# A change to a kernel

A Trainium2 kernel in raw Bass. Each change is traced through the code before it is run; then its result is given, and at the end why.

## The inputs

From the reference program:

~~~python
D_MODEL = 1024
BATCH = 1
SEQ = 256
DEPTH = 2
M_HEADS = 4
M_HEAD_DIM = 256
M_WIDTH = M_HEADS * M_HEAD_DIM
M_CHUNK = 128
CONV_WIDTH = 5
ATT_SLOTS = 8
ATT_HEAD_DIM = 64
ATT_PATTERNS = ((128, 1), (512, 4), (2048, 16))
N_PATTERNS = 3
ATT_HEADS = ATT_SLOTS * N_PATTERNS
ATT_WIDTH = ATT_HEADS * ATT_HEAD_DIM
ATT_OUT = ATT_SLOTS * ATT_HEAD_DIM
D_FF = -(-8 * D_MODEL // (3 * 256)) * 256
DN_ALPHA = (2 * DEPTH) ** 0.25
DN_BETA = (8 * DEPTH) ** -0.25
LN_EPS = 1e-5
NEG = -1e30
IN_SECTIONS = (2 * M_WIDTH, M_WIDTH, M_WIDTH, 4 * M_HEADS, 3 * ATT_WIDTH, 2 * D_MODEL)
N_IN = sum(IN_SECTIONS)
CTX_LEN = 256
GRID_W = 64
N_MIXERS = 4
MLP_HIDDEN = 4 * D_MODEL
N_MOD = 6
NORM_EPS = 1e-6
NEG_INF = -1e30
ATTN_HEADS = 16
ATTN_KV_HEADS = 4
ATTN_GROUP = ATTN_HEADS // ATTN_KV_HEADS
HEAD_DIM = D_MODEL // ATTN_HEADS
WINDOW = 128
ATTN_BLOCK = 128
ROPE_BASE = 10000.0
ROPE_AXIS_DIM = HEAD_DIM // 2
ROPE_FREQS = ROPE_AXIS_DIM // 2
GLA_HEADS = 4
GLA_VAL_DIM = D_MODEL
def setup_inputs(seed=0):
    out = dict(first_inputs(seed))
    for name, value in second_inputs(seed + 1).items():
        if name != "x":
            out[name + "_2"] = value
    return out
def setup_inputs(seed=0):
    import zlib
    import numpy as np
    out = dict(_drawn_inputs(seed))
    spreads = {}
    factors = {'conv_w': 5.326,
     'conv_b': 58.199,
     'gn_w': 8.0,
     'b_ada': 5.21,
     'g_pre_mix_2': 4.575,
     'g_post_mix_2': 6.206,
     'g_pre_mlp_2': 6.005,
     'g_post_mlp_2': 6.824,
     'attn_sink_2': 8.0,
     'gla_gate_bias_2': 3.632,
     'gla_g_norm_2': 40.021}
    for name, (base, spread) in spreads.items():
        noise = np.random.default_rng([zlib.crc32(name.encode()), seed]).standard_normal(out[name].shape)
        drawn = base * np.exp(spread * noise) if base else spread * noise
        out[name] = jnp.asarray(drawn.astype(out[name].dtype))
    for name, factor in factors.items():
        out[name] = (out[name] * factor).astype(out[name].dtype)
    return out
~~~

## The kernel

This version passes the check below. Parts that the changes do not touch are left out, as marked.

~~~python
import concourse.bass as bass
import concourse.mybir as mybir
import numpy as np
from contextlib import ExitStack
F32 = mybir.dt.float32
ALU = mybir.AluOpType
ACT = mybir.ActivationFunctionType
AX = mybir.AxisListType
P = 128
D = 1024
KD = D // P
T = 256
NT = T // P
DEPTH = 2
PW = 512
# ... lines 16 to 28 left out
COL_V = 2 * M_WIDTH
COL_O = COL_V + M_WIDTH
COL_GATE = COL_O + M_WIDTH
COL_A = COL_GATE + 4 * M_HEADS
# ... lines 33 to 39 stand in the diff
ADA_SLOTS = 2
ADA_LATER = [8 + i for i in range(16)]
ADA_EARLY = (4, 8)
START_ORDER = [0, 4, 1, 5, 2, 6, 3, 7]
WIDE = KH * PW
HEADS_PER_ADA = 4
ADA_TAIL = list(range(20, 24))
ADA_NEXT = list(range(8))
# ... lines 48 to 59 left out
    for half in range(2):
# ... lines 61 to 65 left out
G_HEADS, G_DK, G_DV, G_CHUNK, G_TAU = 4, 128, 256, 64, 16.0
MLP = 4 * D
MT = MLP // P
# ... lines 69 to 75 left out
def half_panels():
    return [(l, w, k0 + h, min(KH, k - h), c0, cols) for l, w, k0, k, c0, cols in PANELS for h in range(0, k, KH)]
def second_constants():
# ... lines 79 to 91 left out
    attn = [rot, np.cos(ang), np.sin(ang), band]
    k, q = i[:, None], i[None, :]
    same = (k // G_CHUNK) == (q // G_CHUNK)
    gla = [same & (k <= q), (k // G_CHUNK) < (q // G_CHUNK), same & (k >= q), (k // G_CHUNK) > (q // G_CHUNK)]
# ... lines 96 to 102 left out
def first_constants():
# ... lines 104 to 114 left out
    for tt in range(NT):
        rows = tc[tt * P:tt * P + P]
        for g, (win, dil) in enumerate(PATTERNS):
# ... lines 118 to 125 left out
def memory(sizes):
    at, out = 0, {}
    for name, n in sizes:
        out[name] = at
        at += n
# ... lines 131 to 137 stand in the diff
                   ("STAT", 32), ("GATE", 288), ("UT", KD * T), ("QK", 16 * T), ("SIG", KD * T), ("AQ", 12 * T),
                   ("AK", 12 * T), ("VM", NT * M_WIDTH), ("VA", NT * A_WIDTH), ("WORK", 12 * T)])
M2, ARENA2 = memory([("X", 4 * D), ("SM2", 384), ("UT2", KD * 2 * T), ("GT2", 32 * 2 * T + 320)])
M2 = {k: v + M["H"] for k, v in M2.items()}
ARENA = max(ARENA, ARENA2 + M["H"])
STAGES = [*(f"layer {l}" for l in range(DEPTH)), "attn", "gla"]
def minis(n):
    return [(h, s) for h in range(M_HEADS) for s, lag in ((3, 5), (2, 4), (1, 3), (0, 1)) if n == 2 * h + lag]
class Progress:
    phase = ""
    def __init__(self, engine, marks):
        self.engine, self.marks, self.count, self.phase_now = engine, marks, 0, ""
    def step(self, name=None):
        self.count += 1
        if name is not None:
            self.marks[Progress.phase, self.engine, name] = self.count
        return 1
    def drained(self, key):
        if key is None:
            return self.step()
        self.marks[Progress.phase, "drainer", key] = self.engine
        return self.step(key + " drained")
    def at(self, name):
        return self.marks.get((Progress.phase, self.engine, name), 1)
    def start(self, phase):
        self.over()
        Progress.phase, self.count, self.phase_now = phase, 0, phase
# ... lines 165 to 169 left out
def program(nc, a, out, marks):
    with ExitStack() as ctx:
# ... lines 172 to 176 left out
        rows1_in, rows2_in = sem("rows1_in"), sem("rows2_in")
        panel_in = [sem(f"panel{i}_in") for i in range(RING)]
        panels_free = sem("panels_free")
        ada_in = [sem(f"ada{i}_in") for i in range(ADA_SLOTS)]
        start_in = [sem(f"start{q}_in") for q in ADA_NEXT]
# ... lines 182 to 187 left out
        PE, AC, DV = (Progress(n, marks) for n in ("pe", "act", "dve"))
        def area(start, *shape):
            n = int(np.prod(shape))
            v = arena[:, start:start + n]
            if len(shape) == 1:
                return v
            names = "abcd"[:len(shape)]
            return v.rearrange(f"p ({' '.join(names)}) -> p {' '.join(names)}", **dict(zip(names, shape)))
        ring = area(M["RING"], RING, KH, PW)
# ... lines 197 to 208 left out
        H = area(M["H"], NT, D)
# ... lines 210 to 259 left out
        dg_next = area(M["CST"] + 6 * P + 2 * T, 4, P)
# ... lines 261 to 266 left out
        X = area(M2["X"], 4, D)
        sm = M2["SM2"]
        sink8 = area(sm, HEADS)
        ssq = area(sm + 16, 2, 4)
# ... lines 271 to 278 left out
        UT2 = area(M2["UT2"], KD, 2 * T)
        G0 = M2["GT2"]
# ... lines 281 to 308 left out
        def aux(at):
            return area(at, D), area(at + D, 4, P), area(at + D + 4 * P, 2, PW), area(at + 2 * D + 4 * P, D)
        def flat2(x):
            return x.rearrange("p a b -> p (a b)")
        def start_panel(q):
            n = START_ORDER.index(q)
            if n == 0:
                return area(M["CROW"] + CK, 2, CK)
            return area(M["QK"] + (n - 1) * 2 * CK if n < 6 else M["VA"] + (n - 6) * 2 * CK, 2, CK)
        def slot(n, k, cols):
            if cols == WIDE:
                return ring[:, n % RING, :, :].rearrange("p a b -> p (a b)").unsqueeze(1)
            return ring[:, n % RING, :k, :cols]
        def half_source(job, q):
            return a["w_ada"][job, q * HP:q * HP + HP, :].rearrange("(c p) k -> p c k", p=P)
        def settled(engine, stage):
# ... lines 325 to 332 stand in the diff
        @block.tensor
        def _(pe):
            st = {"next": 0, "tenant": {}, "held": set(), "panel": 0, "free": 0}
            def open_tile(key):
                b = st["next"]
                while b in st["held"]:
                    b = (b + 1) % 8
                st["next"] = (b + 1) % 8
                if b in st["tenant"]:
                    drained(*st["tenant"][b])
                st["tenant"][b] = key, Progress.phase
                marks[Progress.phase, "bank", key] = b
                return banks[b]
            def mm(out, lhsT, rhs, start=True, stop=True, done=None, t=False):
                if t:
                    ins = nc.tensor.transpose(out, lhsT, rhs)
                else:
                    ins = nc.tensor.matmul(out, lhsT, rhs, start=start, stop=stop)
                if done:
                    ins.then_inc(pe_done, PE.step(done + " full"))
                elif st["free"]:
                    ins.then_inc(panels_free, st["free"])
                    st["free"] = 0
            def panel(k=KD):
                w = []
                for h in range(0, k, KH):
                    n = st["panel"]
                    st["panel"] += 1
                    pe.wait_ge(panel_in[n % RING], 16 * (n // RING + 1))
                    w += [ring[:, n % RING, i, :] for i in range(min(KH, k - h))]
                return w
            def wide():
                n = st["panel"]
                st["panel"] += 1
                pe.wait_ge(panel_in[n % RING], 16 * (n // RING + 1))
                return ring[:, n % RING, :, :].rearrange("p a b -> p (a b)")
            def release(w):
                st["free"] += -(-len(w) // KH)
            def drained(key, stage=None):
                stage = stage or Progress.phase
                who = marks.get((stage, "drainer", key))
                if who == "act":
                    pe.wait_ge(act_of[stage], AC.of(stage, key + " drained"))
                if who == "dve":
                    pe.wait_ge(dve_of[stage], DV.of(stage, key + " drained"))
# ... lines 378 to 437 left out
            for l in range(DEPTH):
                PE.start(f"layer {l}")
                stage = f"layer {l}"
# ... lines 441 to 447 left out
                tiles = []
# ... lines 449 to 475 left out
                for p in range(4):
                    w = panel()
                    for n in range(2):
                        feature_tiles(f"QK {2 * p + n}", w, n, UT)
                        if p == 0 and n == 1:
# ... lines 481 to 483 left out
                            jobs = [[(upper, 0)], [(ones, 0), (upper, 1)], [(lower, 0), (ones, 1)], [(lower, 1)]]
# ... lines 485 to 507 left out
                def scores(u):
# ... lines 509 to 511 left out
                    for tt in range(NT):
                        keys = [f"SC {2 * u + e} {tt}" for e in range(2)]
                        tiles = [open_tile(k) for k in keys]
# ... lines 515 to 529 left out
                def values(u):
# ... lines 531 to 538 left out
                    steps = [(0, 0, 0, T), (0, 1, 0, T)] + [(g, tt, tt * P, P) for g in (1, 2) for tt in range(NT)]
# ... lines 540 to 601 left out
                for p in range(6):
                    w1, w3 = panel(), None
                    for n in range(2 if p < 5 else 1):
                        feature_tiles(f"W1 {j}", w1, n, UT)
                        w3 = w3 or panel()
# ... lines 607 to 610 left out
                for p in range(2):
                    keys = [f"W2 {p} {tt}" for tt in range(NT)]
                    tiles = [open_tile(k) for k in keys]
# ... lines 614 to 624 left out
                    if p == 0 and l == DEPTH - 1:
                        for j in range(4):
                            key = f"C {j}"
                            ps = open_tile(key)
                            pe.wait_ge(dve_done, DV.at("dg C"))
# ... lines 630 to 633 left out
            def normed_transposes(tag, dg, tiles_):
                per = 4 // tiles_
                for j in range(KD // per):
                    key = f"{tag} {j}"
                    ps = open_tile(key)
                    for e in range(per):
                        for tt in range(tiles_):
                            pe.wait_ge(dve_done, DV.at(f"dg {tag} {tt}"))
# ... lines 642 to 650 left out
            def mlp(tag, tiles_, extra):
                wide = tiles_ * P
                j = 0
                per = 4 // tiles_
                for p in range(MLP // PW):
                    w = panel()
                    for n in range(4 // per):
                        key = f"{tag} in {j}"
                        ps = open_tile(key)
                        for e in range(per):
                            for i in range(KD):
                                c = (n * per + e) * P
                                mm(ps[:, e * wide:e * wide + wide], w[i][:, c:c + P], UT2[:, i, :wide], start=(i == 0),
                                   stop=(i == KD - 1), done=key if e == per - 1 and i == KD - 1 else None)
                        extra(j)
                        j += 1
                    release(w)
                hid = GT2 if tiles_ == 4 else GT2n
                for p in range(2):
                    keys = [f"{tag} out {p} {tt}" for tt in range(tiles_)]
                    tiles = [open_tile(k) for k in keys]
                    for kg in range(MT // KD):
                        w = panel()
                        if p == 0 and kg == 0:
                            pe.wait_ge(act_done, AC.at(f"{tag} hidden"))
                        for tt in range(tiles_):
                            for i in range(KD):
                                k = KD * kg + i
# ... lines 679 to 684 stand in the diff
            def keys_values(key, w, t0):
                ps = open_tile("K" + key)
                for j in range(2):
                    for k in range(KD):
                        mm(ps[:, j * T:j * T + T], w[k][:, j * P:j * P + P], UT2[:, k, t0:t0 + T], start=(k == 0),
# ... lines 690 to 692 left out
                for e in range(2):
                    for k in range(KD):
                        mm(ps[:, e * T:e * T + T], UT2[:, k, t0 + e * P:t0 + e * P + P], w[k][:, T:2 * T], start=(k == 0),
                           stop=(k == KD - 1), done="V" + key if e and k == KD - 1 else None)
                yield
            w_kv = panel()
            pe.wait_ge(act_of[last], AC.of(last, "C 3 drained"))
            context = keys_values("C", w_kv, T)
            next(context)
            for tt in range(NT):
                pe.wait_ge(dve_done, DV.at(f"dg X {tt}"))
# ... lines 704 to 740 left out
            def scores(t):
                pe.wait_ge(dve_done, DV.at(f"rope {t}"))
                for tt in range(2):
                    keys = [f"SL {t} {e} {tt}" for e in range(2)]
                    tiles = [open_tile(k) for k in keys]
# ... lines 746 to 749 left out
                tiles = [open_tile(k) for k in keys]
# ... lines 751 to 819 left out
            w_o[1] = panel()
# ... lines 821 to 823 left out
            release(w_o[0])
            mixed(1, 0, range(7, 8), w_o[1])
            for tt in range(1, 4):
                mixed(1, tt, range(8), w_o[1])
            release(w_o[1])
            st["held"].clear()
# ... lines 830 to 840 stand in the diff
            normed_transposes("X", dg_next, 4)
            for j in range(8):
                drained(f"X {j}")
            def gz_(h):
# ... lines 845 to 850 left out
            for p in range(2):
                w = panel()
                for n in range(2):
                    feature_tiles(f"GG {2 * p + n}", w, n, UT2[:, :, :T])
# ... lines 855 to 951 left out
        def _(act):
            def func(out, x, f, **kw):
                return nc.scalar.activation(out, x, f, **kw)
# ... lines 955 to 1009 left out
            for l in range(DEPTH):
                AC.start(f"layer {l}")
                stage = f"layer {l}"
# ... lines 1013 to 1108 left out
                act.dma_start(rows[:, :, :].rearrange("p a b -> p (a b)"),
                              a["ln_mid"][l].partition_broadcast(P)).then_inc(rows2_in, 16)
# ... lines 1111 to 1135 left out
                if l == DEPTH - 1:
                    act.dma_start(area(M["CST"] + 2 * P, NC2), a["consts_attn"]).then_inc(par2_in, 16)
# ... lines 1138 to 1143 left out
                gate_row("g2", 1)
                if l == DEPTH - 1:
                    act.wait_ge(dve_done, DV.at("W3 10 drained"))
                    act.wait_ge(params_in, 16 + 32 * DEPTH)
# ... lines 1148 to 1152 left out
                    for tt in range(NT):
                        root_of("ln2", tt)
                else:
# ... lines 1156 to 1162 stand in the diff
                func(norm_places(at)[3][:, :PW], ps[:, :PW], ACT.Square, accum_out=ssq[:, half, tt:tt + 1]).then_inc(
                    act_done, AC.step())
            def x_root(tag, at, tt):
                act.wait_ge(act_done, AC.count)
                func(norm_places(at)[3], X[:, tt, :], ACT.Square, accum_out=xsq[:, tt:tt + 1]).then_inc(
                    act_done, AC.step())
# ... lines 1169 to 1175 stand in the diff
                func(aux1[:, :tiles_], ssq[:, 0, :tiles_], ACT.Identity, scale=1.0 / D, bias=RMS_EPS).then_inc(act_done, AC.step())
                for tt in range(tiles_):
                    squares(tag, at, tt, 1)
                    act.wait_ge(act_done, AC.count)
                    func(roots[:, 0, tt:tt + 1], ssq[:, 1, tt:tt + 1], ACT.Sqrt, scale=1.0 / D, bias=aux1[:, tt:tt + 1]).then_inc(
                        act_done, AC.step(f"{tag} root {tt}"))
                    if after:
                        act.wait_ge(dve_done, DV.at(f"{tag} x {tt}"))
                        x_root(after, at, tt)
            def modulated2(tag, j, tiles_, sec):
                act.wait_ge(pe_done, PE.at(f"{tag} {j} full"))
                ps = tile(f"{tag} {j}")
                if tiles_ == 4:
# ... lines 1189 to 1192 left out
                else:
                    for e in range(2):
                        ft = 2 * j + e
                        func(UT2[:, ft, :T], ps[:, e * T:e * T + T], ACT.Identity, scale=colX[:, 0, ft:ft + 1],
                            bias=adac[:, sec, ft:ft + 1]).then_inc(
                            act_done, AC.drained(f"{tag} {j}" if e else None))
            def mlp(tag, tiles_, extra):
                hid = GT2 if tiles_ == 4 else GT2n
                per = 4 // tiles_
                for j in range(MT // per):
                    act.wait_ge(pe_done, PE.at(f"{tag} in {j} full"))
                    ps = tile(f"{tag} in {j}")
                    x = hid[:, per * j:per * j + per, :].rearrange("p a b -> p (a b)")
                    func(x, ps[:, :], ACT.Relu).then_inc(act_done, AC.drained(f"{tag} in {j}"))
# ... lines 1207 to 1212 stand in the diff
            for tt in range(NT):
                act.wait_ge(dve_of[last], DV.of(last, f"x {tt}"))
                act.wait_ge(act_done, AC.count)
                func(csq, H[:, tt, :], ACT.Square, accum_out=xsq[:, tt:tt + 1]).then_inc(act_done, AC.step())
# ... lines 1217 to 1219 left out
            for tt, h in ((0, 0), (0, 1), (1, 0)):
                act.wait_ge(pe_done, PE.at(f"X {tt} {h} full"))
                ps = tile(f"X {tt} {h}")
                for e in range(4):
                    ft = 4 * h + e
                    func(UT2[:, ft, tt * P:tt * P + P], ps[:, e * P:e * P + P], ACT.Identity, scale=colX[:, 0, ft:ft + 1],
                        bias=adac[:, 0, ft:ft + 1]).then_inc(act_done, AC.drained(f"X {tt} {h}" if e == 3 else None))
            def keys_values(key, t0):
                act.wait_ge(pe_done, PE.at(f"K{key} full"))
                func(KT[:, :, t0:t0 + T], tile("K" + key).rearrange("p (a b) -> p a b", a=2), ACT.Copy).then_inc(
# ... lines 1230 to 1233 left out
            for tt in range(2):
                func(X[:, 2 + tt, :], ctx_early[:, tt, :], ACT.Copy).then_inc(act_done, AC.step())
# ... lines 1236 to 1241 left out
            def latent_exps(t, e):
# ... lines 1243 to 1245 left out
                for tt in range(2):
                    func(lat[:, tt, :], lat[:, tt, :], ACT.Exp, scale=HD ** -0.5, bias=st_[:, 1, tt:tt + 1],
                        accum_out=st_[:, 2, tt:tt + 1]).then_inc(act_done, AC.step())
                n = 8 * (t // 4) + 4 * e + t % 4
                func(st_[:, 3, :], st_[:, 1, :], ACT.Exp, bias=sinks[:, n:n + 1]).then_inc(act_done, AC.step(f"hexp {t} {e}"))
            def context_exps(t, e):
# ... lines 1252 to 1256 left out
                for tt in range(2):
                    func(con[:, tt, :], ps[:, tt * T:tt * T + T], ACT.Exp, scale=HD ** -0.5,
                        bias=st_[:, 1, 2 + tt:3 + tt], accum_out=st_[:, 2, 2 + tt:3 + tt]).then_inc(
# ... lines 1260 to 1285 left out
            turned_probs(7, 1)
            values(7)
            act.dma_start(norm_places("attn")[0], a["post"][0].partition_broadcast(P)).then_inc(rows1_in, 16)
            norm_roots("mix", "attn", 4, "Y")
# ... lines 1290 to 1302 stand in the diff
            act.dma_start(area(M["CST"] + 2 * P, 4 * P + 2 * T), a["consts_gla"]).then_inc(par2_in, 16)
            act.wait_ge(dve_done, DV.at("colX X"))
            for j in range(0, 8, 2):
                modulated2("X", j, 4, 0)
# ... lines 1307 to 1330 left out
            for j in range(4):
                act.wait_ge(pe_done, PE.at(f"GG {j} full"))
                drain(f"GG {j}", flat(gOT[:, 2 * j:2 * j + 2, :]), ACT.Silu).then_inc(act_done, AC.drained(f"GG {j}"))
                if j == 0:
                    act.wait_ge(pe_done, PE.at("DN full"))
                    ps = tile("DN")
                    func(gDT[:64, :], ps[:64, :], ACT.Copy).then_inc(act_done, AC.drained("DN"))
# ... lines 1338 to 1346 left out
            def gq(h):
                act.wait_ge(pe_done, PE.at(f"GQ {h} full"))
                ps = tile(f"GQ {h}")
                func(gQT[:, h, :], ps[:, :T], ACT.Copy, scale=G_DK ** -0.5).then_inc(act_done, AC.drained(f"GQ {h}"))
# ... lines 1351 to 1390 left out
        def _(dve):
            V = nc.vector
            st = {"ada": 0}
            def tt_(out, x, y, op):
                return V.tensor_tensor(out, x, y, op)
# ... lines 1396 to 1399 left out
            def ada(q, n, conds, cols=(0, 1)):
# ... lines 1401 to 1406 left out
            def products(w, q, conds, cols=(0, 1)):
                for c in cols:
                    for i, (tag, at) in enumerate(conds):
                        last = i == len(conds) - 1
# ... lines 1411 to 1415 left out
                        stt(w[:, c, :] if last else junk, w[:, c, :], 1.0, crow[:, at, :], ALU.mult, ALU.mult,
                            accum_out=dst).then_inc(dve_done, DV.step(f"{tag} {q}"))
# ... lines 1418 to 1489 left out
            def dve_mini(h, s):
                if s == 0:
                    dve.wait_ge(pe_done, PE.at(f"A {h} full"))
                    ps = tile(f"A {h}")
                    row = ps[:, :].rearrange("p (d s) -> p d s", d=2).unsqueeze(2).to_broadcast([P, 2, NT, T])
# ... lines 1495 to 1590 left out
            def gate(key):
                marks[Progress.phase, "dve", key] = DV.count
            dve.sem_inc(ada_free, ADA_SLOTS)
            def ada_turn(q, conds, cols=(0, 1)):
                n = st["ada"]
                st["ada"] += cols[-1] == 1
                ada(q, n, conds, cols)
            for l in range(DEPTH):
                DV.start(f"layer {l}")
                stage = f"layer {l}"
# ... lines 1601 to 1714 left out
                for p in range(2):
# ... lines 1716 to 1722 left out
                    for n in range(2):
# ... lines 1724 to 1728 left out
                        tt_(sg[:, 2 * n + 1, :], ps[:, :], sg[:, 2 * n + 1, :], ALU.mult).then_inc(
                            dve_done, DV.drained(f"WB {j}"))
                        dve.wait_ge(dve_done, DV.count)
                        tt_(x, x, sg[:, 2 * n + 1, :], ALU.add).then_inc(dve_done, DV.step(f"mix {j}"))
# ... lines 1733 to 1740 left out
                dve.wait_ge(rows2_in, 16 * (l + 1))
                affine("U")
                for j in range(FFT // 2):
# ... lines 1744 to 1746 left out
                    tt_(GT[:, 2 * j:2 * j + 2, :].rearrange("p a b -> p (a b)"), ps[:, :], sg[:, j % 4, :], ALU.mult).then_inc(
# ... lines 1748 to 1765 left out
                dve.wait_ge(act_done, AC.at("g2 1 drained"))
# ... lines 1767 to 1771 left out
                if l < DEPTH - 1:
                    normalise("ln2")
            def modulated2(tag, j, tiles_, sec):
                dve.wait_ge(pe_done, PE.at(f"{tag} {j} full"))
                ps = tile(f"{tag} {j}")
                if tiles_ == 4:
                    for x, sh in ((0, adac), (1, adacx)):
                        ts(UT2[:, j, x * T:x * T + T], ps[:, x * T:x * T + T], colX[:, x, j:j + 1], sh[:, sec, j:j + 1],
                            ALU.mult, ALU.add).then_inc(
                            dve_done, DV.drained(f"{tag} {j}" if x else None))
                else:
                    for e in range(2):
                        ft = 2 * j + e
# ... lines 1785 to 1791 stand in the diff
                for x in rows_used:
                    tt_(grow[:, x, :], grow[:, x, :], gp, ALU.mult).then_inc(dve_done, DV.step())
                for tt in range(tiles_):
                    dve.wait_ge(act_done, AC.at(f"{tag} root {tt}"))
                    dve.wait_ge(dve_done, DV.count)
                    stt(mean_sq[:, 0:1], ssq[:, 1, tt:tt + 1], 1.0 / D, aux1[:, tt:tt + 1], ALU.mult, ALU.add).then_inc(
                        dve_done, DV.step())
                    dve.wait_ge(dve_done, DV.count)
# ... lines 1800 to 1807 stand in the diff
                            dve_done, DV.drained(key))
                    dve.wait_ge(dve_done, DV.count)
                    x = X[:, tt, :]
# ... lines 1811 to 1816 stand in the diff
            for tt in range(NT):
                diagonal("X", dgc[:, 2 + tt:3 + tt, :], xsq[:, tt:tt + 1], roots[:, 1, tt:tt + 1], rst[:, 1, tt:tt + 1], tt)
            dve.wait_ge(pe_done, PE.at("X 1 1 full"))
            ps = tile("X 1 1")
            for e in range(4):
                ft = 4 + e
                ts(UT2[:, ft, P:2 * P], ps[:, e * P:e * P + P], colX[:, 0, ft:ft + 1], adac[:, 0, ft:ft + 1], ALU.mult,
                   ALU.add).then_inc(dve_done, DV.drained("X 1 1" if e == 3 else None))
            def rope(key, x, n):
# ... lines 1826 to 1828 left out
                tt_(turned[:, :n, :], y, sinT.unsqueeze(1).to_broadcast([P, n, T]), ALU.mult).then_inc(
                    dve_done, DV.drained(key))
                tt_(x, x, cosT.unsqueeze(1).to_broadcast([P, n, T]), ALU.mult).then_inc(dve_done, DV.step())
                dve.wait_ge(dve_done, DV.count)
                tt_(x, x, turned[:, :n, :], ALU.add).then_inc(dve_done, DV.step(key.replace("R", "rope ").replace("  ", " ")))
            def masked(t, e):
# ... lines 1835 to 1839 left out
                for tt in range(2):
                    dve.wait_ge(pe_done, PE.at(f"SL {t} {e} {tt} full"))
                    tt_(lat[:, tt, :], tile(f"SL {t} {e} {tt}")[:, :], band[:, tt, :], ALU.add).then_inc(
# ... lines 1843 to 1851 left out
            def probabilities(t, e):
# ... lines 1853 to 1856 left out
                tt_(st_[:, 4, :], st_[:, 2, :], st_[:, 3, :], ALU.add).then_inc(dve_done, DV.step())
# ... lines 1858 to 1877 left out
            for q in range(16, 20):
                ada_turn(q, [("ada", 1), ("adax", 2)])
            dve.wait_ge(act_done, AC.at("g1x 1 drained"))
            post("mix", "attn", 4, (0, 1), rows1_in, 16, "Y", norm_places("attn")[1])
            dve.wait_ge(dve_done, DV.count)
# ... lines 1883 to 1896 stand in the diff
            V.memset(gst[:, 8:9], 0.0).then_inc(dve_done, DV.step("dg X 0"))
            for tt in range(1, 4):
                marks[Progress.phase, "dve", f"dg X {tt}"] = 1
# ... lines 1900 to 1904 left out
            def decays(h):
# ... lines 1906 to 1912 left out
                stt(z, z, 0.0, lo, ALU.min, ALU.subtract).then_inc(dve_done, DV.step())
# ... lines 1914 to 1916 left out
                for d in range(2):
                    V.tensor_tensor_scan(gL[:, h % 2, d, :], keep, gZ[:, d, :], 0.0, ALU.mult, ALU.add).then_inc(
# ... lines 1919 to 1922 left out
                tt_(gL[:, h % 2, 1, :], gL[:, h % 2, 1, :], gZ[:, 1, :], ALU.subtract).then_inc(dve_done, DV.step(f"gsum {h}"))
            def arguments(h):
# ... lines 1925 to 1927 left out
                tt_(chunked(gQD[:, 1, :]), ends[1], chunked(b[:, 1, :T]), ALU.subtract).then_inc(dve_done, DV.step())
                tt_(chunked(gKE[:, 0, :T]), chunked(b[:, 0, :T]), ends[0], ALU.subtract).then_inc(dve_done, DV.step())
                ts(gKE[:, 0, T:], b[:, 0, T:], b[:, 0, 2 * T - 1:2 * T], None, ALU.subtract).then_inc(
                    dve_done, DV.step(f"gargs {h}"))
            def products_of(h):
# ... lines 1933 to 1935 left out
                for e in range(2):
                    tt_(gQD[:, e, :], gQD[:, e, :], gQT[:, h, :], ALU.mult).then_inc(dve_done, DV.step())
                    tt_(gKI[:, e, :], gKI[:, e, :], gKT[:, h, :T], ALU.mult).then_inc(dve_done, DV.step())
                    tt_(gKE[:, e, :], gKE[:, e, :], gKT[:, h, :], ALU.mult).then_inc(dve_done, DV.step())
                dve.wait_ge(dve_done, DV.count)
                for e in range(2):
# ... lines 1942 to 1945 left out
                    tt_(ql[:, :, 1 - e, :], q[:, :, 1 - e, :], dec, ALU.mult).then_inc(dve_done, DV.step())
# ... lines 1947 to 2028 left out
        def _(pool):
# ... lines 2030 to 2034 left out
            jobs = [(l if q in ADA_LATER else l + 1, q) for l in range(DEPTH + 1) for q in ADA_LATER + ADA_NEXT]
# ... lines 2036 to 2038 left out
def host_layout(inputs):
    def tiles(v):
# ... lines 2041 to 2060 left out
    ada = np.zeros((2 * DEPTH, 6 * D, CK), np.float32)
# ... lines 2062 to 2090 left out
def kernel(**inputs):
# ... lines 2092 to 2094 left out
    marks = {}
# ... lines 2096 to 2102 left out
~~~

## The check

Each version is built for the chip and then run in the instruction-level simulator with its race detector on. The run must end, and the outputs must be finite and agree with the reference within bounds. A version can fail by a data race, a semaphore race, a deadlock, NaN or inf, wrong values, a read of memory that it has not written, or a refusal by the build. The simulator fills memory that was never written with NaN and refuses most reads of bytes that still belong to an earlier tile.

## Change 1, to the kernel above

~~~diff
--- before.py
+++ after.py
@@ -33,7 +33,8 @@
 COL_GB = COL_A + 3 * A_WIDTH
 RES = 2
 SLOPES = np.exp2(-8.0 * np.arange(1, NPAT * SLOTS + 1, dtype=np.float32) / (NPAT * SLOTS)).astype(np.float32).reshape(NPAT, SLOTS)
-RING = 7
+RING = 6
+ORDER = (1, 2, 4, 5, 7, 6, 3)
 KH = KD // 2
 HP = 256
 CK = D + 4
@@ -131,7 +132,7 @@
     return out, at
 NCST = 4 * P + 2 * NT * T + NT * PW
 NPAR = 16 * TAPS + 16 + KD + 16 + KD * 16 + 4 * KD
-M, ARENA = memory([("RING", RING * KH * PW), ("ADAW", ADA_SLOTS * 2 * CK), ("JUNK", CK), ("CROW", 3 * CK),
+M, ARENA = memory([("RING", RING * KH * PW), ("COMB", 2048), ("ADAW", ADA_SLOTS * 2 * CK), ("JUNK", CK), ("CROW", 3 * CK),
                    ("SMALL", SMALL2), ("CST", max(NCST, 2 * P + NC2 + NP2)),
                    ("ADAC", 6 * KD), ("ADACX", 6 * KD), ("COLS", 3 * KD), ("GROW", 2 * D),
                    ("H", NT * D), ("PAR", NPAR),
@@ -325,8 +326,16 @@
             engine.wait_ge(pe_of[stage], PE.of(stage, "end"))
             engine.wait_ge(act_of[stage], AC.of(stage, "end"))
             engine.wait_ge(dve_of[stage], DV.of(stage, "end"))
+        def combos(stage, nh):
+            return [area(x, KH, nh) for x in (M["CST"] + 2 * P, M["COMB"], M["COMB"] + KH * nh)]
+        wsum = area(M["CROW"], KH, 2 * P)
+        first_of = {(l, w): min(n for n, j in enumerate(half_panels()) if j[:2] == (l, w))
+                    for l in range(2) for w in ("w_mlp_in", "w_mlp_out")}
+        def quarters(n):
+            a, b = ring[:, n % RING], ring[:, (n + 1) % RING]
+            return a[:, :, :2 * P], b[:, :, :2 * P], a[:, :, 2 * P:], b[:, :, 2 * P:]
         def norm_places(tag):
-            return aux({"attn": G0 + 12288, "gla": G0, "attn mlp": M2["UT2"], "gla mlp": M2["UT2"]}[tag])
+            return aux({"attn": G0 + 12288, "gla": G0, "attn mlp": G0, "gla mlp": M2["UT2"]}[tag])
         def tile(key):
             return banks[marks.get((Progress.phase, "bank", key), 0)]
         block = ctx.enter_context(nc.Block())
@@ -679,6 +688,55 @@
                                 mm(tiles[tt][:, :PW], hid[:, k, tt * P:tt * P + P], w[i], start=(k == 0),
                                    stop=(k == MT - 1), done=keys[tt] if k == MT - 1 else None)
                         release(w)
+            def operands(q, x, T1, T2, T4):
+                b11, b12, b21, b22 = x
+                return {1: (q[0], b11), 2: (q[1], b21), 4: (q[3], T4), 5: (wsum, T1), 7: (q[2], b12), 6: (q[0], T2), 3: (q[1], b22)}
+            def wait_for(i, name, t_name):
+                if i in (4, 5, 6, 7):
+                    pe.wait_ge(dve_done, DV.at(t_name))
+                if i in (5, 7, 6, 3):
+                    pe.wait_ge(dve_done, DV.at(f"{name} w{i}"))
+            def fast_mlp(tag, l, nh, extra):
+                tcomb = combos(tag, nh)
+                hid = area(G0, MT, 2 * nh)
+                x = [UT2[:, 4 * j:4 * j + 4, nh * n:nh * n + nh] for j in range(2) for n in range(2)]
+                for p in range(MLP // PW):
+                    w = panel()
+                    ops = operands(quarters(first_of[l, "w_mlp_in"] + 2 * p), x, *tcomb)
+                    for i in ORDER:
+                        key = f"{tag} in {p} {i}"
+                        ps = open_tile(key)
+                        wait_for(i, f"{tag} in {p}", f"{tag} x")
+                        for e in range(2):
+                            for k in range(KH):
+                                mm(ps[:, e * nh:e * nh + nh], ops[i][0][:, k, e * P:e * P + P], ops[i][1][:, k, :], start=(k == 0),
+                                   stop=(k == KH - 1), done=key if e and k == KH - 1 else None)
+                    release(w)
+                    extra(p)
+                for p in range(2):
+                    tiles = {}
+                    for kg in range(MT // KD):
+                        w = panel()
+                        x = [hid[:, KD * kg + 4 * j:KD * kg + 4 * j + 4, nh * n:nh * n + nh] for j in range(2) for n in range(2)]
+                        ops = operands(quarters(first_of[l, "w_mlp_out"] + 8 * p + 2 * kg), x, *tcomb)
+                        for i in ORDER:
+                            key = f"{tag} out {p} {i}"
+                            if kg == 0:
+                                tiles[i] = open_tile(key)
+                                st["held"].add(marks[Progress.phase, "bank", key])
+                            name = f"{tag} out {p} {kg}"
+                            if i in (1, 2) and p == 0:
+                                pe.wait_ge(act_done, AC.at(f"{tag} hidden {2 * kg + 1}"))
+                            wait_for(i, name, f"{name} x")
+                            last = kg == MT // KD - 1
+                            for u in range(nh // P):
+                                for k in range(KH):
+                                    end = u == nh // P - 1 and k == KH - 1
+                                    done = key if end and last else f"{name} {i}" if end else None
+                                    mm(tiles[i][:, u * 2 * P:(u + 1) * 2 * P], ops[i][1][:, k, u * P:u * P + P], ops[i][0][:, k, :],
+                                       start=(kg == 0 and u == 0 and k == 0), stop=(last and end), done=done)
+                        release(w)
+                    st["held"].clear()
             PE.start("attn")
             pe_done, act_done, dve_done = pe_of["attn"], act_of["attn"], dve_of["attn"]
             last = f"layer {DEPTH - 1}"
@@ -830,11 +888,11 @@
             normed_transposes("Y", norm_places("attn")[1], 4)
             for j in range(8):
                 drained(f"Y {j}")
-            def attn_extra(j):
-                if j == 16:
+            def attn_extra(p):
+                if p == 6:
                     gate_row("g2", adac[:, 5, :])
                     gate_row("g2x", adacx[:, 5, :])
-            mlp("mlp", 4, attn_extra)
+            fast_mlp("mlp", 0, T, attn_extra)
             PE.start("gla")
             pe_done, act_done, dve_done = pe_of["gla"], act_of["gla"], dve_of["gla"]
             settled(pe, "attn")
@@ -1156,7 +1214,7 @@
                     root("ln2")
             def flat(x):
                 return x.rearrange("p a b -> p (a b)")
-            def squares(tag, at, tt, half):
+            def plain_squares(tag, at, tt, half):
                 act.wait_ge(pe_done, PE.at(f"{tag} {half} {tt} full"))
                 ps = tile(f"{tag} {half} {tt}")
                 act.wait_ge(act_done, AC.count)
@@ -1169,7 +1227,18 @@
                 act.wait_ge(act_done, AC.count)
                 func(roots[:, 1, tt:tt + 1], xsq[:, tt:tt + 1], ACT.Sqrt, scale=1.0 / D, bias=RMS_EPS).then_inc(
                     act_done, AC.step(f"{tag} x root {tt}"))
-            def norm_roots(tag, at, tiles_, after):
+            def fast_squares(tag, at, tt, half, nh):
+                n = tt * P // nh
+                for i in range(2):
+                    act.wait_ge(dve_done, DV.at(f"{tag} {half} c{i + 1}{n + 1}"))
+                act.wait_ge(act_done, AC.count)
+                func(norm_places(at)[3][:, :PW], area(M2["UT2"], 4, D)[:, tt, PW * half:PW * half + PW], ACT.Square,
+                    accum_out=ssq[:, half, tt:tt + 1]).then_inc(act_done, AC.step())
+            def norm_roots(tag, at, tiles_, after, nh=0):
+                if nh:
+                    squares = lambda tag, at, tt, half: fast_squares(tag, at, tt, half, nh)
+                else:
+                    squares = plain_squares
                 for tt in range(tiles_):
                     squares(tag, at, tt, 0)
                 act.wait_ge(act_done, AC.count)
@@ -1207,6 +1276,29 @@
                     act.wait_ge(act_done, AC.count)
                     func(x, x, ACT.Square).then_inc(act_done, AC.step(f"{tag} hidden" if j == MT // per - 1 else None))
                     extra(j)
+            def fast_mlp(tag, nh, extra, post_row):
+                hid = area(G0, MT, 2 * nh)
+                for p in range(MLP // PW):
+                    act.wait_ge(pe_done, PE.at(f"{tag} in {p} 1 full"))
+                    func(hid[:, 4 * p:4 * p + 2, nh:], tile(f"{tag} in {p} 1")[:, :2 * nh].rearrange("p (a b) -> p a b", a=2),
+                        ACT.Copy).then_inc(act_done, AC.drained(f"{tag} in {p} 1"))
+                    for i, n in ((1, 1), (2, 2), (2, 1), (1, 2)):
+                        act.wait_ge(dve_done, DV.at(f"{tag} in {p} c{i}{n}"))
+                        t = 4 * p + 2 * (i - 1)
+                        x = hid[:, t:t + 2, nh * (n - 1):nh * n]
+                        func(x, x, ACT.Relu).then_inc(act_done, AC.step())
+                        act.wait_ge(act_done, AC.count)
+                        func(x, x, ACT.Square).then_inc(act_done, AC.step(f"{tag} hidden {p}" if (i, n) == (1, 2) else None))
+                    extra(p)
+                t = nh // P
+                for p in range(2):
+                    if p:
+                        act.wait_ge(pe_done, PE.at(f"{tag} out 1 1 3 full"))
+                        post_row()
+                    act.wait_ge(pe_done, PE.at(f"{tag} out {p} 1 full"))
+                    func(area(M2["UT2"], 4, D)[:, t:2 * t, PW * p:PW * p + 2 * P],
+                        tile(f"{tag} out {p} 1")[:, :2 * nh].rearrange("p (a b) -> p a b", b=2 * P), ACT.Copy).then_inc(
+                        act_done, AC.drained(f"{tag} out {p} 1"))
             AC.start("attn")
             pe_done, act_done, dve_done = pe_of["attn"], act_of["attn"], dve_of["attn"]
             last = f"layer {DEPTH - 1}"
@@ -1290,13 +1382,14 @@
             act.wait_ge(dve_done, DV.at("colX Y"))
             for j in range(0, 8, 2):
                 modulated2("Y", j, 4, 3)
-            def attn_extra(j):
-                if j == 16:
+            def attn_extra(p):
+                if p == 6:
                     gate_row("g2", 0)
                     gate_row("g2x", 1)
-            mlp("mlp", 4, attn_extra)
-            act.dma_start(norm_places("attn mlp")[0], a["post"][1].partition_broadcast(P)).then_inc(rows2_in, 16)
-            norm_roots("mlp out", "attn mlp", 4, "next")
+            def attn_post_row():
+                act.dma_start(norm_places("attn mlp")[0], a["post"][1].partition_broadcast(P)).then_inc(rows2_in, 16)
+            fast_mlp("mlp", T, attn_extra, attn_post_row)
+            norm_roots("mlp out", "attn mlp", 4, "next", T)
             AC.start("gla")
             pe_done, act_done, dve_done = pe_of["gla"], act_of["gla"], dve_of["gla"]
             settled(act, "attn")
@@ -1785,7 +1878,7 @@
                         ts(UT2[:, ft, :T], ps[:, e * T:e * T + T], colX[:, 0, ft:ft + 1], adac[:, sec, ft:ft + 1], ALU.mult,
                             ALU.add).then_inc(
                             dve_done, DV.drained(f"{tag} {j}" if e else None))
-            def post(tag, at, tiles_, rows_used, rows_sem, n, after=None, dg=None):
+            def post(tag, at, tiles_, rows_used, rows_sem, n, after=None, dg=None, fast=False):
                 gp, _, tmp, _ = norm_places(at)
                 dve.wait_ge(rows_sem, n)
                 dve.wait_ge(dve_done, DV.count)
@@ -1800,8 +1893,11 @@
                     reciprocal_root(rst[:, 0, tt:tt + 1], roots[:, 0, tt:tt + 1], mean_sq[:, 0:1], newton2[:, 0:1])
                     for half in range(2):
                         key = f"{tag} {half} {tt}"
-                        dve.wait_ge(pe_done, PE.at(key + " full"))
-                        ps = tile(key)
+                        if fast:
+                            ps = area(M2["UT2"], 4, D)[:, tt, PW * half:PW * half + PW]
+                        else:
+                            dve.wait_ge(pe_done, PE.at(key + " full"))
+                            ps = tile(key)
                         dve.wait_ge(dve_done, DV.count)
                         stt(tmp[:, half, :], ps[:, :], rst[:, 0, tt:tt + 1],
                             grow[:, rows_used[tt // 2], PW * half:PW * half + PW], ALU.mult, ALU.mult).then_inc(
@@ -1811,6 +1907,107 @@
                     tt_(x, x, tmp.rearrange("p a b -> p (a b)"), ALU.add).then_inc(dve_done, DV.step(f"{tag} x {tt}"))
                     if after:
                         diagonal(after, dg[:, tt:tt + 1, :], xsq[:, tt:tt + 1], roots[:, 1, tt:tt + 1], rst[:, 1, tt:tt + 1], tt)
+            def panel_sums(name, n, i, after):
+                a11, a12, a21, a22 = quarters(n)
+                if i == 5:
+                    for m in (n, n + 1):
+                        dve.wait_ge(panel_in[m % RING], 16 * (m // RING + 1))
+                    if after:
+                        dve.wait_ge(pe_done, PE.at(f"{after} full"))
+                    tt_(wsum, a21, a22, ALU.add).then_inc(dve_done, DV.step(f"{name} w5"))
+                    dve.wait_ge(dve_done, DV.count)
+                    tt_(a21, a11, a21, ALU.subtract).then_inc(dve_done, DV.step(f"{name} w7"))
+                elif i == 6:
+                    dve.wait_ge(pe_done, PE.at(f"{after} full"))
+                    tt_(a11, wsum, a11, ALU.subtract).then_inc(dve_done, DV.step(f"{name} w6"))
+                else:
+                    dve.wait_ge(pe_done, PE.at(f"{after} full"))
+                    dve.wait_ge(dve_done, DV.count)
+                    tt_(a12, a12, a11, ALU.subtract).then_inc(dve_done, DV.step(f"{name} w3"))
+            def token_sums(name, x, tcomb, again):
+                (b11, b12, b21, b22), (T1, T2, T4) = x, tcomb
+                dve.wait_ge(dve_done, DV.count)
+                if again:
+                    tt_(T2, b12, b11, ALU.add).then_inc(dve_done, DV.step())
+                    dve.wait_ge(dve_done, DV.count)
+                    tt_(T1, b22, T2, ALU.subtract).then_inc(dve_done, DV.step())
+                else:
+                    tt_(T1, b12, b11, ALU.subtract).then_inc(dve_done, DV.step())
+                    dve.wait_ge(dve_done, DV.count)
+                    tt_(T2, b22, T1, ALU.subtract).then_inc(dve_done, DV.step())
+                    tt_(b12, b22, b12, ALU.subtract).then_inc(dve_done, DV.step())
+                dve.wait_ge(dve_done, DV.count)
+                tt_(T4, T2, b21, ALU.subtract).then_inc(dve_done, DV.step(f"{name} x"))
+            def first_sum(name, c, read):
+                dve.wait_ge(act_done, AC.at(f"{name} 1 drained"))
+                dve.wait_ge(pe_done, PE.at(f"{name} 2 full"))
+                tt_(c[1, 1], c[1, 2], read(2), ALU.add).then_inc(dve_done, DV.drained(f"{name} 2"))
+                marks[Progress.phase, "dve", f"{name} c11"] = DV.count
+            def product_sums(name, c, read):
+                def sum_of(to, x, i, op, done=None):
+                    dve.wait_ge(dve_done, DV.count)
+                    tt_(to, x, read(i), op).then_inc(dve_done, DV.drained(f"{name} {i}") if done is None else DV.step())
+                    if done:
+                        marks[Progress.phase, "dve", f"{name} {done}"] = DV.count
+                dve.wait_ge(pe_done, PE.at(f"{name} 6 full"))
+                dve.wait_ge(dve_done, DV.count)
+                tt_(c[1, 2], c[1, 2], read(6), ALU.add).then_inc(dve_done, DV.drained(f"{name} 6"))
+                dve.wait_ge(dve_done, DV.count)
+                tt_(c[2, 1], c[1, 2], read(7), ALU.add).then_inc(dve_done, DV.drained(f"{name} 7"))
+                tt_(c[1, 2], c[1, 2], read(5), ALU.add).then_inc(dve_done, DV.step())
+                dve.wait_ge(dve_done, DV.count)
+                tt_(c[2, 2], c[2, 1], read(5), ALU.add).then_inc(dve_done, DV.drained(f"{name} 5"))
+                marks[Progress.phase, "dve", f"{name} c22"] = DV.count
+                dve.wait_ge(dve_done, DV.count)
+                tt_(c[2, 1], c[2, 1], read(4), ALU.subtract).then_inc(dve_done, DV.drained(f"{name} 4"))
+                marks[Progress.phase, "dve", f"{name} c21"] = DV.count
+                dve.wait_ge(pe_done, PE.at(f"{name} 3 full"))
+                tt_(c[1, 2], c[1, 2], read(3), ALU.add).then_inc(dve_done, DV.drained(f"{name} 3"))
+                marks[Progress.phase, "dve", f"{name} c12"] = DV.count
+            def fast_mlp(tag, l, nh, between):
+                tcomb = combos(tag, nh)
+                hid = area(G0, MT, 2 * nh)
+                x = [UT2[:, 4 * j:4 * j + 4, nh * n:nh * n + nh] for j in range(2) for n in range(2)]
+                jobs = [(f"{tag} in {p}", first_of[l, "w_mlp_in"] + 2 * p) for p in range(MLP // PW)]
+                dve.wait_ge(act_done, AC.at("Y 6 drained" if nh == T else "Y 2 drained"))
+                token_sums(f"{tag}", x, tcomb, False)
+                panel_sums(*jobs[0], 5, None)
+                for p, (name, n) in enumerate(jobs):
+                    c = {(i, m): hid[:, 4 * p + 2 * i - 2:4 * p + 2 * i, nh * (m - 1):nh * m] for i in (1, 2) for m in (1, 2)}
+                    read = lambda i: tile(f"{name} {i}")[:, :2 * nh].rearrange("p (a b) -> p a b", a=2)
+                    panel_sums(name, n, 6, f"{name} 1")
+                    panel_sums(name, n, 3, f"{name} 2")
+                    first_sum(name, c, read)
+                    between(p)
+                    if p + 1 < len(jobs):
+                        panel_sums(*jobs[p + 1], 5, f"{name} 5")
+                    product_sums(name, c, read)
+                out_ = area(M2["UT2"], 4, D)
+                steps = [(p, kg) for p in range(2) for kg in range(MT // KD)]
+                done = lambda p, kg, i: f"{tag} out {p} {i}" if kg == MT // KD - 1 else f"{tag} out {p} {kg} {i}"
+                for at, (p, kg) in enumerate(steps):
+                    name = f"{tag} out {p} {kg}"
+                    n = first_of[l, "w_mlp_out"] + 2 * at
+                    x = [hid[:, KD * kg + 4 * j:KD * kg + 4 * j + 4, nh * m:nh * m + nh] for j in range(2) for m in range(2)]
+                    before = done(*steps[at - 1], 6) if at else f"{jobs[-1][0]} 6"
+                    last = before[:-1] + "5"
+                    panel_sums(name, n, 5, last)
+                    if p == 0:
+                        dve.wait_ge(act_done, AC.at(f"{tag} hidden {2 * kg + 1}"))
+                    dve.wait_ge(pe_done, PE.at(f"{before} full"))
+                    token_sums(name, x, tcomb, p == 1)
+                    if at and kg == 0:
+                        product_sums(f"{tag} out {p - 1}", c, read)
+                    panel_sums(name, n, 6, done(p, kg, 1))
+                    panel_sums(name, n, 3, done(p, kg, 2))
+                    between(8 + at)
+                    if kg == MT // KD - 1:
+                        t = nh // P
+                        c = {(i, m): out_[:, t * (m - 1):t * m, PW * p + 2 * P * (i - 1):PW * p + 2 * P * i] for i in (1, 2) for m in (1, 2)}
+                        key = f"{tag} out {p}"
+                        read = lambda i, key=key: tile(f"{key} {i}")[:, :2 * nh].rearrange("p (a b) -> p a b", b=2 * P)
+                        first_sum(key, c, read)
+                product_sums(f"{tag} out 1", c, read)
             DV.start("attn")
             pe_done, act_done, dve_done = pe_of["attn"], act_of["attn"], dve_of["attn"]
             ts(sink8, sinks, HD ** 0.5, None, ALU.mult).then_inc(dve_done, DV.step())
@@ -1883,14 +2080,17 @@
             gain_columns("Y", 1, 3, True)
             for j in range(1, 8, 2):
                 modulated2("Y", j, 4, 3)
-            for q in ADA_TAIL:
-                ada_turn(q, [("ada", 1), ("adax", 2)])
-            gate("g2")
-            gate("g2x")
-            for q in ADA_NEXT:
-                ada_turn(q, [("next", 1), ("nextx", 2)])
+            def turn(at):
+                if at < 4:
+                    ada_turn(ADA_TAIL[at], [("ada", 1), ("adax", 2)])
+                    if at == 3:
+                        gate("g2")
+                        gate("g2x")
+                elif at < 12:
+                    ada_turn(ADA_NEXT[at - 4], [("next", 1), ("nextx", 2)])
+            fast_mlp("mlp", 0, T, turn)
             dve.wait_ge(act_done, AC.at("g2x 1 drained"))
-            post("mlp out", "attn mlp", 4, (0, 1), rows2_in, 16 * (DEPTH + 1), "next", dg_next)
+            post("mlp out", "attn mlp", 4, (0, 1), rows2_in, 16 * (DEPTH + 1), "next", dg_next, True)
             DV.start("gla")
             pe_done, act_done, dve_done = pe_of["gla"], act_of["gla"], dve_of["gla"]
             settled(dve, "attn")
~~~

### Trace

1. Hunks, in order.
- RING goes from 7 to 6, and ORDER = (1, 2, 4, 5, 7, 6, 3) appears.
- COMB (2048 floats) is added. One ring slot is KH*PW = 2048 floats, so the arena total is unchanged.
- Helpers `combos`, `wsum`, `first_of` and `quarters` are added. The "attn mlp" aux area moves from UT2 to G0.
- TensorE gets `operands`, `wait_for` and `fast_mlp` (seven products per panel), and its `attn_extra` now fires at p == 6.
- ScalarE gets `fast_squares`, `fast_mlp` and `attn_post_row`, and `norm_roots` takes nh.
- VectorE `post` gets `fast`, which reads SBUF in the UT2 area instead of PSUM.
- VectorE gets `panel_sums`, `token_sums`, `first_sum`, `product_sums` and `fast_mlp`. The ada turns move into `turn`.

2. Is the algebra right? `quarters` gives a11 = k half 1, columns 0-255; a12 = k half 2, the same columns; a21 and a22 are columns 256-511. S1 = a21+a22 (wsum), S3 = a11-a21, S2 = S1-a11, S4 = a12-S2. T1 = b12-b11, T2 = b22-T1, T3 = b22-b12 (in b12), T4 = T2-b21. The products are M1 = a11·b11, M2 = a12·b21, M4 = a22·T4, M5 = S1·T1, M7 = S3·T3, M6 = S2·T2 and M3 = S4·b22. The sums are c11 = M1+M2, c12 = M1+M6+M5+M3, c21 = M1+M6+M7-M4 and c22 = M1+M6+M7+M5. This is Winograd's form and it is correct. With `again`, T2 = T3+b11 and T1 = b22-T2, which is also correct, since b12 already holds T3.

3. Are panel quarters overwritten while TensorE reads them? w6 overwrites a11 after `{name} 1 full`. w3 overwrites a12 after `{name} 2 full`. a21 is read only by product 7, which waits for w7. The last write is w3, for which product 3 waits, so a `panels_free` increment on a later matmul covers the VectorE accesses too.

4. wsum holds 1024 floats at CROW, inside slot 0 (CK = 1028). The ada turns here use slots 1 and 2. Each rewrite waits for the previous product 5, whose name is `before[:-1] + "5"`, for example "mlp in 7 5" at at = 0. TensorE marks that name.

5. T1 occupies CST+256 to CST+1280, and dg_next starts at CST+6P+2T = CST+1280, so they only touch. T2 and T4 fill COMB exactly. Token sums of a new group wait for the previous product 6, which follows products 4 and 5 in issue order; the Trainium skill's TensorE page says matmuls complete in program order.

6. PSUM in the out stage: `tiles[i][:, u*2P:(u+1)*2P]` with u = 0, 1 fills 512 fp32, one bank. Start is set only at kg = 0, u = 0, k = 0. The skill's PSUM page says such a matmul clears the bits of the whole bank over its quadrants, so u = 1 first overwrites and then adds. Both halves keep accumulating over kg = 0..3, which holds up.

7. Output placement: ScalarE copies M1 to `[t:2t, PW*p:PW*p+2P]`, which equals c[1,2] with t = 2. The post row DMA into G0..G0+1023 (hid tiles 0, 1) waits for "mlp out 1 1 3 full", after kg = 0 of p = 1. Nothing overlaps.

8. Operands: each VectorE sum takes at most one PSUM input. In `product_sums`, "6 full" covers 4, 5 and 7 as well, and 3 has its own wait. The dependent reads of c12 and c21 each follow a `wait_ge(dve_done, DV.count)`.

9. Banks in the out stage. For p = 0 seven tiles are opened and held: with s the first bank, products 1, 2, 4, 5, 7, 6, 3 take s..s+6, and next is s+7. `held.clear()` follows. For p = 1, product 1 takes s+7. Product 2 takes bank s, whose tenant is key "mlp out 0 1". Product 4 takes s+1, tenant "mlp out 0 2". Each open calls `drained(*st["tenant"][b])`.

10. What does `drained("mlp out 0 1")` wait for? It reads `marks[stage, "drainer", key]` and then that engine's "... drained" mark. ScalarE records this key in its copy: `AC.drained(f"{tag} out {p} 1")`. Does anyone else record the same key? `post` is called with tag "mlp out" and sets `key = f"{tag} {half} {tt}"`. At half = 0, tt = 1 that is also "mlp out 0 1", in the same phase "attn". Its store still ends in `DV.drained(key)`, and the `fast` branch changes only where ps comes from and leaves out the wait for TensorE.

11. Which record wins? `drained` writes `self.marks[Progress.phase, "drainer", key] = self.engine`, and `step` stores the latest count; both overwrite. TensorE's block is traced before VectorE's, and `at` falls back to 1 for a missing mark, so the counts it uses must come from an earlier trace with complete marks. The lines of `kernel` that repeat the trace are left out, but forward waits cannot work otherwise. In that complete table the drainer of "mlp out 0 1" is "dve", and its count is that of the `post` step for half 0, tt 1. The keys "mlp out 0 2" and "mlp out 0 3" are likewise pushed from `first_sum` and `product_sums` to the later `post` steps for tt 2 and 3.

12. Follow the wait. TensorE, at p = 1, kg = 0, product 2, waits for dve_done to reach the `post` step. VectorE traces `post` after `fast_mlp`, which holds `panel_sums(name, n, 3, done(1, 0, 2))`, a wait for "mlp out 1 0 2 full". That increment belongs to the very product 2 TensorE has not started. VectorE therefore never reaches `post`, and the two wait on each other.

13. Could another bank rotation avoid it? p = 1 opens seven of eight banks, so it reuses at least six of p = 0's seven. Three of those tenants (1, 2, 3) carry colliding keys, so at least two are waited for whatever s is. In the old code TensorE's "mlp out" keys were the same ones `post` drained, so names matched by design; the product numbers now alias the token tile numbers.

14. Remaining places. Turns 0..11 all run (8 in the in stage, 4 in the out stage), and gate "g2" is marked at turn 3, before TensorE's use after p = 6. Whether RING = 6 suffices elsewhere depends on left-out lines and stays undecided. The sums and layouts show no fault.

15. Weighing: the key collision is met on every schedule, in the second half of the out projection. TensorE waits for a `post` step that lies behind VectorE's wait for TensorE. Forecast: a deadlock.

Verdict before the run: it deadlocks (chance of passing: 4 in 100).

### Result

The version deadlocked.

~~~text
DeadlockException: Deadlock detected!
simulate(): machine quiescent with 37 timeline(s) still parked — deadlock:
  Core 0: DVE waits for PE, PE waits for DVE.
  Core 0: DVE is stuck at I-11259 (EventSemaphore, just before kernel.py:1488): pe_done attn (Sem102) is 238 and must be >= 239. PE I-5568 (Matmult, kernel.py:359) would add 1, but comes 7 instructions after I-5561, where PE is stuck; 26 more instructions would add to it.
  Core 0: PE is stuck at I-5561 (Matmult, kernel.py:359): dve_done attn (Sem110) is 491 and must be >= 542. DVE I-11260 (TensorTensor,
~~~

## Trying a fix

Steps 10 to 12 found it. DVE, at 238 of 239, awaits product 2's last matmul I-5568, seven after I-5561. There PE awaits 542 at 491, the aliased `post` step. The fast `post` reads no PSUM, so it must record no drainer. The DVE text is cut.

~~~diff
--- before.py
+++ after.py
@@ -1902,5 +1902,5 @@
                         stt(tmp[:, half, :], ps[:, :], rst[:, 0, tt:tt + 1],
                             grow[:, rows_used[tt // 2], PW * half:PW * half + PW], ALU.mult, ALU.mult).then_inc(
-                            dve_done, DV.drained(key))
+                            dve_done, DV.drained(None if fast else key))
                     dve.wait_ge(dve_done, DV.count)
                     x = X[:, tt, :]
~~~

`drained(None)` still counts one step, so no semaphore total moves. Keys 1, 2 and 3 then resolve to the ScalarE copy, `first_sum` and `product_sums`, all reachable before TensorE's reuse of the banks. The normal `post` is untouched. What remains is a second fault that the deadlock hid in the post area at G0 or in the later phase with six ring slots; the printed waits there look complete, so a pass is likely. Chance of passing: 84 in 100.

The patched version passed the check.

The run confirms that the wait closes in the simulator and that neither the G0 post area nor the later phase hid a second fault there; the patched version was not run on a chip. The patch cures the fault: it drops only the false drainer record, keeps the step and its count, and adds no wait. It gives up no part of the change, and the same line also covers the half 1 keys.

## Why change 1 failed

The rule is in the code: `marks` keeps one drainer per phase and key, and one count per phase, engine and name, so of two drains of one key, TensorE's `drained` finds only the one traced later. Before the change `mlp` opened and `post` drained the same tiles under the same names. The waits are real semaphore waits, and the Trainium skill's page on debugging hangs names unsatisfiable waits as a cause, so a chip would hang too (not run).

The trace in hindsight. The forecast was right. Steps 9 to 12 decided it, and they hold. The message's 26 further instructions fit product 2 of p = 1, kg = 0: of 28 increments in p = 1, one is done and one is the awaited one. Step 11 rested on left-out lines, the repeated trace in `kernel`; the count TensorE needed supports it. Counting printed steps from 491 gives 520 at the end of `fast_mlp` (1 for w3, 21 for three more groups, 1 for `first_sum`, 6 for `product_sums`), so 542 falls beyond it, as step 12 says. Step 14's doubt about RING = 6 is settled for this simulator by the patched version, which keeps it.

To carry over. When a change renumbers the PSUM tiles under an existing key prefix, or takes one of their readers off PSUM, list every call that still records a drain with that prefix in the same phase. Check that the record left for each key belongs to the last read of the tile opened under that key.
